# Interleaving the two latent projections (c_q and c_kv) at the start of the layer, chunk by chunk

A Trainium2 kernel in Tile, reviewed for correctness before it was run.

## The reference

~~~python
import math
import jax, jax.numpy as jnp
from jax import lax
import numpy as np
D_MODEL = 2048
BATCH = 1
SEQ = 256
DEPTH = 1
MLA_HEADS = 8
Q_LORA = 512
KV_LORA = 512
QK_NOPE = 128
QK_ROPE = 64
V_DIM = 128
ROPE_THETA = 10000.0
Q_BLOCK = 128
DIL_HEADS = 8
DIL_DIM = 128
DIL_PATTERNS = ((128, 1), (512, 4), (2048, 16))
DIL_BLOCK = 64
N_BRANCH = 2
D_FF = -(-8 * D_MODEL // (3 * 256)) * 256
RMS_EPS = 1e-6
NEG_INF = -1e30
D_IN = Q_LORA + KV_LORA + QK_ROPE + 3 * DIL_HEADS * DIL_DIM + N_BRANCH * D_MODEL
kernel_name = "hybrid_mla_dilated_gated_encoder"
def rms_norm(x, g):
    xf = x.astype(jnp.float32)
    y = xf * lax.rsqrt(jnp.mean(xf * xf, axis=-1, keepdims=True) + RMS_EPS)
    return (y * g.astype(jnp.float32)).astype(x.dtype)
def rope_tables(seq):
    inv = ROPE_THETA ** (-jnp.arange(0, QK_ROPE, 2, dtype=jnp.float32) / QK_ROPE)
    ang = jnp.arange(seq, dtype=jnp.float32)[:, None] * inv[None, :]
    return jnp.cos(ang), jnp.sin(ang)
def apply_rope(x, cos, sin):
    x1, x2 = jnp.split(x, 2, axis=-1)
    c = cos.astype(x.dtype)
    s = sin.astype(x.dtype)
    return jnp.concatenate([x1 * c - x2 * s, x1 * s + x2 * c], axis=-1)
def alibi_slopes(n_heads):
    return jnp.power(2.0, -8.0 * jnp.arange(1, n_heads + 1, dtype=jnp.float32) / n_heads)
def mla_attention(q_nope, q_rope, k_nope, k_rope, v):
    B, S, H, _ = q_nope.shape
    nq = S // Q_BLOCK
    scale = (QK_NOPE + QK_ROPE) ** -0.5
    def to_blocks(t):
        return jnp.moveaxis(t.reshape(B, nq, Q_BLOCK, *t.shape[2:]), 1, 0)
    def attend(blk):
        qn, qr = blk
        s = (jnp.einsum('bqhd,bkhd->bhqk', qn, k_nope, preferred_element_type=jnp.float32)
             + jnp.einsum('bqhd,bkd->bhqk', qr, k_rope, preferred_element_type=jnp.float32)) * scale
        p = jax.nn.softmax(s, axis=-1).astype(v.dtype)
        return jnp.einsum('bhqk,bkhd->bqhd', p, v)
    o = lax.map(attend, (to_blocks(q_nope), to_blocks(q_rope)))
    return jnp.moveaxis(o, 0, 1).reshape(B, S, H, v.shape[-1])
def strided_band_attention(q, k, v, slopes, n_side, dil):
    B, S, H, D = q.shape
    L = S // dil
    nb = -(-L // DIL_BLOCK)
    Lp = nb * DIL_BLOCK
    def to_sub(t):
        return t.reshape(B, L, dil, H, D).transpose(0, 2, 1, 3, 4)
    qs = jnp.pad(to_sub(q), ((0, 0), (0, 0), (0, Lp - L), (0, 0), (0, 0)))
    qs = qs.reshape(B, dil, nb, DIL_BLOCK, H, D)
    def windows(t):
        tp = jnp.pad(to_sub(t), ((0, 0), (0, 0), (DIL_BLOCK, DIL_BLOCK + Lp - L), (0, 0), (0, 0)))
        tb = tp.reshape(B, dil, nb + 2, DIL_BLOCK, H, D)
        return jnp.concatenate([tb[:, :, :-2], tb[:, :, 1:-1], tb[:, :, 2:]], axis=3)
    kw = windows(k)
    vw = windows(v)
    qi = jnp.arange(DIL_BLOCK)[:, None]
    kj = jnp.arange(3 * DIL_BLOCK)[None, :]
    delta = kj - DIL_BLOCK - qi
    kpos = (jnp.arange(nb)[:, None] - 1) * DIL_BLOCK + jnp.arange(3 * DIL_BLOCK)[None, :]
    valid = (jnp.abs(delta) <= n_side)[None] & ((kpos >= 0) & (kpos < L))[:, None, :]
    bias = -slopes[:, None, None] * (dil * jnp.abs(delta)).astype(jnp.float32)[None]
    s = jnp.einsum('bcnqhd,bcnkhd->bcnhqk', qs, kw, preferred_element_type=jnp.float32) * (D ** -0.5)
    s = jnp.where(valid[:, None], s + bias, NEG_INF)
    m = jnp.max(s, axis=-1, keepdims=True)
    p = jnp.exp(s - m)
    l = jnp.sum(p, axis=-1)
    o = jnp.einsum('bcnhqk,bcnkhd->bcnqhd', p.astype(v.dtype), vw).astype(jnp.float32)
    o = o / jnp.swapaxes(l, -1, -2)[..., None]
    lse = jnp.swapaxes(m[..., 0] + jnp.log(l), -1, -2)
    o = o.reshape(B, dil, Lp, H, D)[:, :, :L].transpose(0, 2, 1, 3, 4).reshape(B, S, H, D)
    lse = lse.reshape(B, dil, Lp, H)[:, :, :L].transpose(0, 2, 1, 3).reshape(B, S, H)
    return o, lse
def dilated_attention(q, k, v):
    slopes = alibi_slopes(q.shape[2])
    outs, lses = [], []
    for window, dil in DIL_PATTERNS:
        o, lse = strided_band_attention(q, k, v, slopes, window // (2 * dil), dil)
        outs.append(o)
        lses.append(lse)
    w = jax.nn.softmax(jnp.stack(lses), axis=0)
    o = sum(w[g][..., None] * outs[g] for g in range(len(DIL_PATTERNS)))
    return o.astype(v.dtype)
def hybrid_layer(x, cos, sin, g_mix, w_in, b_gate, g_cq, w_uq, g_ckv, w_ukv,
                 g_q_nope, g_q_rope, g_k_nope, g_k_rope, g_q_dil, g_k_dil,
                 w_o_mla, w_o_dil, w_o, g_ffn, w_gate_up, w_down):
    B, S, _ = x.shape
    h = rms_norm(x, g_mix)
    proj = h @ w_in
    dh = DIL_HEADS * DIL_DIM
    cuts = np.cumsum([Q_LORA, KV_LORA, QK_ROPE, dh, dh, dh]).tolist()
    c_q, c_kv, k_r, q_d, k_d, v_d, gate = jnp.split(proj, cuts, axis=-1)
    q = (rms_norm(c_q, g_cq) @ w_uq).reshape(B, S, MLA_HEADS, QK_NOPE + QK_ROPE)
    q_nope, q_rope = jnp.split(q, [QK_NOPE], axis=-1)
    q_nope = rms_norm(q_nope, g_q_nope)
    q_rope = apply_rope(rms_norm(q_rope, g_q_rope), cos[:, None, :], sin[:, None, :])
    kv = (rms_norm(c_kv, g_ckv) @ w_ukv).reshape(B, S, MLA_HEADS, QK_NOPE + V_DIM)
    k_nope, v_a = jnp.split(kv, [QK_NOPE], axis=-1)
    k_nope = rms_norm(k_nope, g_k_nope)
    k_rope = apply_rope(rms_norm(k_r, g_k_rope), cos, sin)
    o_a = mla_attention(q_nope, q_rope, k_nope, k_rope, v_a)
    y_a = o_a.reshape(B, S, MLA_HEADS * V_DIM) @ w_o_mla
    qd = rms_norm(q_d.reshape(B, S, DIL_HEADS, DIL_DIM), g_q_dil)
    kd = rms_norm(k_d.reshape(B, S, DIL_HEADS, DIL_DIM), g_k_dil)
    vd = v_d.reshape(B, S, DIL_HEADS, DIL_DIM)
    o_b = dilated_attention(qd, kd, vd)
    y_b = o_b.reshape(B, S, dh) @ w_o_dil
    g = jax.nn.sigmoid((gate + b_gate).astype(jnp.float32)).astype(x.dtype)
    g = g.reshape(B, S, N_BRANCH, D_MODEL)
    x = x + (g[:, :, 0] * y_a + g[:, :, 1] * y_b) @ w_o
    gt, up = jnp.split(rms_norm(x, g_ffn) @ w_gate_up, 2, axis=-1)
    return x + (jax.nn.silu(gt) * up) @ w_down
def setup_inputs(seed: int = 0) -> dict:
    key = jax.random.key(seed)
    ks = jax.random.split(key, 22)
    def dense(k, fan_in, fan_out):
        return jax.random.normal(k, (DEPTH, fan_in, fan_out), jnp.float32) * fan_in ** -0.5
    def gain(k, n):
        return 1.0 + 0.05 * jax.random.normal(k, (DEPTH, n), jnp.float32)
    return {
        "x": jax.random.normal(ks[0], (BATCH, SEQ, D_MODEL), jnp.float32),
        "g_mix": gain(ks[1], D_MODEL),
        "w_in": dense(ks[2], D_MODEL, D_IN),
        "b_gate": 0.02 * jax.random.normal(ks[3], (DEPTH, N_BRANCH * D_MODEL), jnp.float32),
        "g_cq": gain(ks[4], Q_LORA),
        "w_uq": dense(ks[5], Q_LORA, MLA_HEADS * (QK_NOPE + QK_ROPE)),
        "g_ckv": gain(ks[6], KV_LORA),
        "w_ukv": dense(ks[7], KV_LORA, MLA_HEADS * (QK_NOPE + V_DIM)),
        "g_q_nope": gain(ks[8], QK_NOPE),
        "g_q_rope": gain(ks[9], QK_ROPE),
        "g_k_nope": gain(ks[10], QK_NOPE),
        "g_k_rope": gain(ks[11], QK_ROPE),
        "g_q_dil": gain(ks[12], DIL_DIM),
        "g_k_dil": gain(ks[13], DIL_DIM),
        "w_o_mla": dense(ks[14], MLA_HEADS * V_DIM, D_MODEL),
        "w_o_dil": dense(ks[15], DIL_HEADS * DIL_DIM, D_MODEL),
        "w_o": dense(ks[16], D_MODEL, D_MODEL),
        "g_ffn": gain(ks[17], D_MODEL),
        "w_gate_up": dense(ks[18], D_MODEL, 2 * D_FF),
        "w_down": dense(ks[19], D_FF, D_MODEL),
    }
def reference(x, g_mix, w_in, b_gate, g_cq, w_uq, g_ckv, w_ukv,
              g_q_nope, g_q_rope, g_k_nope, g_k_rope, g_q_dil, g_k_dil,
              w_o_mla, w_o_dil, w_o, g_ffn, w_gate_up, w_down):
    cos, sin = rope_tables(x.shape[1])
    for i in range(DEPTH):
        x = hybrid_layer(x, cos, sin, g_mix[i], w_in[i], b_gate[i], g_cq[i], w_uq[i],
                         g_ckv[i], w_ukv[i], g_q_nope[i], g_q_rope[i], g_k_nope[i],
                         g_k_rope[i], g_q_dil[i], g_k_dil[i], w_o_mla[i], w_o_dil[i],
                         w_o[i], g_ffn[i], w_gate_up[i], w_down[i])
    return x
_drawn_inputs = setup_inputs
def setup_inputs(seed=0):
    import zlib
    import numpy as np
    out = dict(_drawn_inputs(seed))
    spreads = {}
    factors = {'g_mix': 3.71,
     'b_gate': 8.0,
     'g_cq': 8.0,
     'g_ckv': 8.0,
     'g_q_nope': 8.0,
     'g_q_rope': 8.0,
     'g_k_nope': 8.0,
     'g_k_rope': 8.0,
     'g_q_dil': 8.0,
     'g_k_dil': 8.0,
     'g_ffn': 7.393}
    for name, (base, spread) in spreads.items():
        noise = np.random.default_rng([zlib.crc32(name.encode()), seed]).standard_normal(out[name].shape)
        drawn = base * np.exp(spread * noise) if base else spread * noise
        out[name] = __import__('jax').numpy.asarray(drawn.astype(out[name].dtype))
    for name, factor in factors.items():
        out[name] = (out[name] * factor).astype(out[name].dtype)
    return out
~~~

## The kernel before

This version passed the check below.

~~~python
import math
from collections import deque
from contextlib import ExitStack
import numpy as np
import concourse.bass as bass
import concourse.tile as tile
from concourse import mybir
from concourse._compat import with_exitstack
from concourse.masks import make_identity
F32 = mybir.dt.float32
F32R = mybir.dt.float32r
AF = mybir.ActivationFunctionType
ALU = mybir.AluOpType
AX = mybir.AxisListType
PSUM = bass.MemoryType.PSUM
P = 128
S = 256
NT = S // P
DM = 2048
KD = DM // P
QL = 512
KVL = 512
H = 8
NOPE = 128
ROPE = 64
DFF = 5632
EPS = 1e-6
NEG = -1e30
PATTERNS = ((128, 1), (512, 4), (2048, 16))
MLA_SCALE = (NOPE + ROPE) ** -0.5
DIL_SCALE = 128 ** -0.5
OFF_B = QL + KVL
OFF_GATE = OFF_B + ROPE + 3 * H * 128
CK = 4
AHEAD = 2
PARTS = ((0, 3), (3, 5), (5, 7), (7, 9), (9, 11))
PRIO = 200
NPAIR = KD // 2
FAST = (2, 4, 6)
FAST_1 = FAST
EITHER = tuple(sorted(set(FAST) | set(FAST_1)))
class Job:
    def __init__(self, gen, after=()):
        self.gen, self.after, self.ready, self.done = gen, tuple(after), 0, False
    def runnable(self, step):
        return not self.done and self.ready <= step and all(a.done for a in self.after)
    def advance(self, step):
        try:
            gap = next(self.gen)
            self.ready = step + gap
        except StopIteration:
            self.done = True
    def finish(self, step):
        for a in self.after:
            a.finish(step)
        while not self.done:
            self.advance(step)
class Group:
    def __init__(self, w, c0, n, ks, lhs, evac, needs=None, sizes=None, fast=FAST):
        self.w, self.c0, self.n, self.ks = w, c0, n, ks
        self.lhs, self.evac, self.needs = lhs, evac, needs or {}
        self.sizes, self.fast = sizes, fast
class Quad:
    def __init__(self, group, i):
        self.group, self.i, self.fast = group, i, i in group.fast
        plain = [k for k in range(NPAIR) if k not in group.fast]
        self.first, self.last = i == plain[0], i == plain[-1]
        self.first_fast, self.last_fast = i == group.fast[0], i == group.fast[-1]
class Flag:
    def __init__(self):
        self.done = False
    def finish(self, step):
        assert self.done
    def advance(self, step):
        pass
@with_exitstack
def layer_kernel(ctx: ExitStack, tc: tile.TileContext, a: dict, out: bass.AP):
    nc = tc.nc
    cp = ctx.enter_context(tc.tile_pool(name="cp", bufs=1))
    tp = ctx.enter_context(tc.tile_pool(name="tp", bufs=28))
    xp = ctx.enter_context(tc.tile_pool(name="xp", bufs=3))
    wp = ctx.enter_context(tc.tile_pool(name="wp", bufs=6))
    sp = ctx.enter_context(tc.tile_pool(name="sp", bufs=4))
    psm = ctx.enter_context(tc.tile_pool(name="psm", bufs=2, space=PSUM))
    pss = ctx.enter_context(tc.tile_pool(name="pss", bufs=2, space=PSUM))
    in_order = ctx.enter_context(ExitStack())
    in_order.enter_context(tc.manual_schedule())
    def t4(shape, name, dt=F32):
        return tp.tile(shape, dt, name=name, tag="t4")
    def small(shape, name):
        return cp.tile(shape, F32, name=name)
    def w8(name):
        return wp.tile([P, 4, 512], F32R, name=name, tag="w8")
    held = {}
    spare = deque()
    def half_side(name):
        if not held:
            return side(name)[:, :512]
        spare.rotate(-1)
        return held["q"][spare[-1]]
    def hold_banks():
        for n in "AB":
            held[n] = psm.tile([P, NT, 512], F32, name=f"m{n}", tag="main")
        for n in "CD":
            held[n] = side(f"s{n}").rearrange("p (t n) -> p t n", t=NT)
        held["q"] = {m: held[n][:, i] for n, ms in (("A", (1, 6)), ("B", (7, 5)), ("C", (3, 2)), ("D", (4, 0)))
                     for i, m in enumerate(ms)}
        spare.extend((1, 6, 7, 5))
    def side(name):
        return pss.tile([P, 1024], F32, name=name, tag="side")
    def f32(ap):
        return ap.bitcast(F32)
    xd = a["x"][0].rearrange("(t p) d -> p t d", p=P)
    od = out[0].rearrange("(t p) d -> p t d", p=P)
    W = {n: a[n][0] for n in ("w_in", "w_uq", "w_ukv", "w_o_mla", "w_o_dil", "w_o", "w_gate_up", "w_down")}
    ident = small([P, P], "ident")
    make_identity(nc, ident)
    mhalf = small([P, 32], "mhalf")
    nc.gpsimd.memset(mhalf, -0.5)
    rows = [("g_cq", 4), ("g_ckv", 4), ("g_q_nope", 1), ("g_k_nope", 1), ("g_q_dil", 1), ("g_k_dil", 1), ("g_ffn", KD)]
    nrow = sum(n for _, n in rows)
    gmix_rows, grow = small([KD, P], "gmix_rows"), small([nrow, P], "grow")
    gmix, gcol = small([P, KD], "gmix"), small([P, nrow + 2], "gcol")
    gat, r0 = {}, 0
    for name, n in rows:
        gat[name] = r0
        r0 += n
    def load_rows():
        for name, n in rows:
            nc.gpsimd.dma_start(grow[gat[name]:gat[name] + n, :], a[name][0].rearrange("(k p) -> k p", p=P))
    xn = [t4([P, NT, 512], f"xn{c}") for c in range(4)]
    def load_x(lo, hi):
        nc.sync.dma_start(xn[lo // 512][:, :, lo % 512:(hi - 1) % 512 + 1], xd[:, :, lo:hi])
    nc.sync.dma_start(gmix_rows, a["g_mix"][0].rearrange("(k p) -> k p", p=P))
    load_x(0, 128)
    pg = side("pg")
    nc.tensor.transpose(pg[:, :KD], gmix_rows, ident[:KD, :KD])
    nc.scalar.copy(gmix, pg[:, :KD])
    gqk_mla, gqk_dil = gcol[:, nrow:nrow + 1], gcol[:, nrow + 1:nrow + 2]
    def job_gains():
        pg = side("pg2")
        nc.tensor.transpose(pg[:, :nrow], grow, ident[:nrow, :nrow])
        nc.scalar.copy(gcol[:, :nrow], pg[:, :nrow])
        nc.vector.tensor_mul(gqk_mla, gain("g_q_nope", 0), gain("g_k_nope", 0))
        nc.vector.tensor_mul(gqk_dil, gain("g_q_dil", 0), gain("g_k_dil", 0))
        return
        yield
    gains = Job(job_gains())
    def gain(name, k):
        if name == "g_mix":
            return gmix[:, k:k + 1]
        i = gat[name] + k
        return gcol[:, i:i + 1]
    def rstd_of(ss, d, name):
        n = math.prod(ss.shape[1:])
        v = small(list(ss.shape), name + "_v")
        r = small(list(ss.shape), name)
        nc.gpsimd.tensor_scalar(v, ss, 1.0 / d, EPS, op0=ALU.mult, op1=ALU.add)
        flat = (lambda z: z) if len(ss.shape) == 2 else (lambda z: z.rearrange("p a b -> p (a b)"))
        nc.gpsimd.tensor_tensor(flat(r), flat(v), mhalf[:, :n], op=ALU.pow)
        return r
    def split_evac(*parts):
        for hi, lo, ps, scale in parts:
            if scale is None:
                nc.scalar.copy(hi, ps)
            else:
                nc.scalar.activation(hi, ps, AF.Copy, scale=scale)
        for hi, lo, ps, scale in parts:
            if scale is None:
                nc.vector.tensor_sub(lo, ps, f32(hi))
            else:
                nc.vector.scalar_tensor_tensor(lo, ps, scale, f32(hi), op0=ALU.mult, op1=ALU.subtract)
    def split_pair(h, l, x):
        nc.scalar.copy(h, x)
        nc.vector.tensor_sub(l, x, f32(h))
    class Act:
        def __init__(self, name, nk):
            self.name, self.nk = name, nk
            self.h, self.l = {}, {}
        def tiles(self, q):
            if q not in self.h:
                self.h[q] = t4([P, 4, S], f"{self.name}h{q}", F32R)
                self.l[q] = t4([P, 4, S], f"{self.name}l{q}", F32R)
            return self.h[q], self.l[q]
        def __call__(self, k):
            return self.h[k // 4][:, k % 4, :], self.l[k // 4][:, k % 4, :]
    def transpose_in(act, k0, nk, src, gname=None):
        ps = side(f"tr_{act.name}{k0}").rearrange("p (k s) -> p k s", s=S)
        for k in range(nk):
            for t in range(NT):
                nc.tensor.transpose(ps[:, k, t * P:(t + 1) * P], src(t, k0 + k), ident)
        h, l = act.tiles(k0 // 4)
        o = k0 % 4
        if gname is None:
            split_evac((h[:, o:o + nk], l[:, o:o + nk], ps[:, :nk], None))
        else:
            split_evac(*((h[:, o + k], l[:, o + k], ps[:, k], gain(gname, k0 + k)) for k in range(nk)))
    xT = Act("xT", KD)
    def job_x(k0, nk):
        transpose_in(xT, k0, nk, lambda t, k: xn[k // 4][:, t, (k % 4) * P:(k % 4 + 1) * P], "g_mix")
        return
        yield
    xjobs, xjob_of = [], {}
    for k, nk in [(0, 1), (1, 1)] + [(k, 2) for k in range(2, KD, 2)]:
        xjobs.append(Job(job_x(k, nk)))
        for i in range(nk):
            xjob_of[k + i] = xjobs[-1]
    ssx = small([P, NT, 4], "ssx")
    st = {}
    def job_xstat():
        for c in range(4):
            sq = t4([P, NT, 512], f"sqx{c}")
            for t in range(NT):
                nc.scalar.activation(sq[:, t], xn[c][:, t], AF.Square, accum_out=ssx[:, t, c:c + 1])
            yield 2
        s2 = small([P, NT], "ssx2")
        nc.vector.tensor_reduce(s2, ssx, axis=AX.X, op=ALU.add)
        st["x"] = rstd_of(s2, DM, "rx")
    xstat = Job(job_xstat())
    jobs = deque()
    limited = deque()
    cT, latjob = {"cq": Act("cqT", 4), "ckv": Act("ckvT", 4)}, {}
    def job_lat(which, ps):
        c = t4([P, NT, 512], which)
        ss = small([P, NT], "ss" + which)
        sq = t4([P, NT, 512], "sq" + which)
        for t in range(NT):
            nc.vector.tensor_scalar_mul(c[:, t], ps[:, t], st["x"][:, t:t + 1])
            nc.scalar.activation(sq[:, t], c[:, t], AF.Square, accum_out=ss[:, t:t + 1])
        st[which] = rstd_of(ss, 512, "r" + which)
        yield 3
        transpose_in(cT[which], 0, 2, lambda t, k: c[:, t, k * P:(k + 1) * P], "g_" + which)
        yield 1
        transpose_in(cT[which], 2, 2, lambda t, k: c[:, t, k * P:(k + 1) * P], "g_" + which)
    def evac_lat(which):
        def evac(ps, step):
            latjob[which] = Job(job_lat(which, ps), [xstat, gains])
            latjob[which].ready = step + 2
            jobs.append(latjob[which])
        return evac
    pb = {}
    segs = (("kr", 0, ROPE), ("qd", ROPE, 1024), ("kd", ROPE + 1024, 1024), ("vd", ROPE + 2048, 1024))
    def seg_tile(n):
        if n not in pb:
            if n == "kr":
                st["kr_tile"] = small([P, NT, ROPE], "kr")
                pb[n] = [st["kr_tile"][:, t] for t in range(NT)]
            elif n == "vd":
                pb[n] = [[t4([P, 1024], f"{n}{t}{c}", F32R) for c in "hl"] for t in range(NT)]
            else:
                pb[n] = [t4([P, 1024], f"{n}{t}") for t in range(NT)]
        return pb[n]
    bdone = {}
    def evac_b(j):
        lo, hi = 448 * j, 448 * (j + 1)
        def evac(ps, step):
            for n, o, w in segs:
                b, e = max(lo, o), min(hi, o + w)
                if b < e:
                    dst = seg_tile(n)
                    rs = [(ps[:, t, b - lo:e - lo], st["x"][:, t:t + 1]) for t in range(NT)]
                    if n == "vd":
                        split_evac(*((dst[t][0][:, b - o:e - o], dst[t][1][:, b - o:e - o], *rs[t]) for t in range(NT)))
                    else:
                        for t, (src, r) in enumerate(rs):
                            nc.scalar.activation(dst[t][:, b - o:e - o], src, AF.Copy, scale=r)
                    if e == o + w:
                        bdone[n].done = True
        return evac
    for n in ("kr", "qd", "kd", "vd"):
        bdone[n] = Flag()
    mla = {}
    def evac_uq(p):
        def evac(ps, step):
            mla["qk", p] = t4([P, 2, NT, 2, NOPE], f"qk{p}")
            mla["r", p] = t4([P, 4, NT, 2, ROPE], f"aux{p}")
            v = ps[:, :, :384].rearrange("p t (h d) -> p t h d", h=2)
            for t in range(NT):
                r = st["cq"][:, t:t + 1]
                nc.scalar.activation(mla["qk", p][:, 0, t], v[:, t, :, :NOPE], AF.Copy, scale=r)
                nc.vector.tensor_scalar_mul(mla["r", p][:, 0, t], v[:, t, :, NOPE:], r)
        return evac
    def evac_ukv(p):
        def evac(ps, step):
            mla["v", p] = t4([P, 2, NT, 2, 128], f"v{p}", F32R)
            v = ps.rearrange("p t (h d) -> p t h d", h=2)
            rs = [st["ckv"][:, t:t + 1] for t in range(NT)]
            for t in range(NT):
                nc.scalar.activation(mla["qk", p][:, 1, t], v[:, t, :, :NOPE], AF.Copy, scale=rs[t])
            split_evac(*((mla["v", p][:, 0, t], mla["v", p][:, 1, t], v[:, t, :, NOPE:], rs[t]) for t in range(NT)))
            attn["mla", p].ready = step + 1
            limited.append(attn["mla", p])
        return evac
    cosd = small([P, NT, ROPE], "cosd")
    sind = small([P, NT, ROPE], "sind")
    gr = small([P, 2, ROPE], "gr")
    rt = small([P, 4, NT, ROPE], "rt")
    tab = {}
    def load_late():
        nc.sync.dma_start(cosd, a["cosd"].rearrange("(t p) d -> p t d", p=P))
        nc.sync.dma_start(sind, a["sind"].rearrange("(t p) d -> p t d", p=P))
        for i, n in enumerate(("g_q_rope", "g_k_rope")):
            src = a[n][0]
            nc.sync.dma_start(gr[:, i, :], bass.AP(tensor=src.tensor, offset=src.offset, ap=[[0, P], [1, ROPE]]))
            for m, tb in enumerate((cosd, sind)):
                nc.vector.tensor_mul(rt[:, 2 * i + m], tb, gr[:, i, None, :].to_broadcast([P, NT, ROPE]))
    def rope(x, A, B, nh, i):
        c = rt[:, 2 * i, :, None, :].to_broadcast([P, NT, nh, ROPE])
        s = rt[:, 2 * i + 1, :, None, :].to_broadcast([P, NT, nh, ROPE])
        nc.vector.tensor_mul(A, x, c)
        nc.vector.tensor_mul(B, x, s)
        h = ROPE // 2
        nc.vector.tensor_sub(x[..., :h], A[..., :h], B[..., h:])
        nc.vector.tensor_add(x[..., h:], B[..., :h], A[..., h:])
    krT = {}
    def job_prep_kr():
        kr = st["kr_tile"]
        ss = small([P, NT], "ss_kr")
        sq = small([P, NT, ROPE], "sq_kr")
        for t in range(NT):
            nc.scalar.activation(sq[:, t], kr[:, t], AF.Square, accum_out=ss[:, t:t + 1])
        r = rstd_of(ss, ROPE, "r_kr")
        yield 2
        aux = t4([P, 4, NT, 2, ROPE], "auxk")
        x = aux[:, 0, :, :1]
        for t in range(NT):
            nc.vector.tensor_scalar_mul(x[:, t, 0], kr[:, t], r[:, t:t + 1])
        rope(x, aux[:, 1, :, :1], aux[:, 2, :, :1], 1, 1)
        km = t4([P, NT, 2, 128], "krm")
        nc.gpsimd.memset(km, 0.0)
        nc.vector.tensor_copy(km[:, :, 0, :ROPE], x[:, :, 0])
        nc.vector.tensor_copy(km[:, :, 1, ROPE:], x[:, :, 0])
        yield 2
        ps = side("krps").rearrange("p (v s) -> p v s", s=S)
        for v in range(2):
            for t in range(NT):
                nc.tensor.transpose(ps[:, v, t * P:(t + 1) * P], km[:, t, v], ident)
        krT["h"] = cp.tile([P, 2, S], F32R, name="krTh")
        krT["l"] = cp.tile([P, 2, S], F32R, name="krTl")
        split_evac((krT["h"], krT["l"], ps[:, :2], None))
    prep = {"kr": Job(job_prep_kr(), [bdone["kr"]])}
    oT = {"mla": Act("oaT", H), "dil": Act("obT", H)}
    def mm3(ps, ah, al, bh, bl, first, last):
        nc.tensor.matmul(ps, ah, bh, start=first, stop=False)
        nc.tensor.matmul(ps, ah, bl, start=False, stop=False)
        nc.tensor.matmul(ps, al, bh, start=False, stop=last)
    def job_attn(kind, p):
        h0 = 2 * p
        nm = f"{kind}{p}"
        if kind == "mla":
            qk, aux = mla["qk", p], mla["r", p]
            ss, v, r = (small([P, 12], f"{nm}{c}") for c in ("ss", "vv", "rr"))
            sq = t4([P, 2, NT, 2, NOPE], nm + "sq")
            for c in range(2):
                nc.scalar.activation(sq[:, c], qk[:, c], AF.Square)
            nc.scalar.activation(aux[:, 1], aux[:, 0], AF.Square)
            nc.vector.tensor_reduce(ss[:, :8], sq.rearrange("p c t h d -> p (c t h) d"), axis=AX.X, op=ALU.add)
            nc.vector.tensor_reduce(ss[:, 8:], aux[:, 1].rearrange("p t h d -> p (t h) d"), axis=AX.X, op=ALU.add)
            for b, e, d in ((0, 8, NOPE), (8, 12, ROPE)):
                nc.gpsimd.tensor_scalar(v[:, b:e], ss[:, b:e], 1.0 / d, EPS, op0=ALU.mult, op1=ALU.add)
            nc.gpsimd.tensor_tensor(r, v, mhalf[:, :12], op=ALU.pow)
            yield 2
            z = qk.rearrange("p c t h d -> p (c t h) d")
            nc.vector.tensor_mul(z, z, r[:, :8, None].to_broadcast([P, 8, NOPE]))
            z = aux[:, 0].rearrange("p t h d -> p (t h) d")
            nc.vector.tensor_mul(z, z, r[:, 8:, None].to_broadcast([P, 4, ROPE]))
            rope(aux[:, 0], aux[:, 1], aux[:, 2], 2, 0)
            yield 2
            q, k = ([qk[:, c, t] for t in range(NT)] for c in range(2))
            g, sc = gqk_mla, MLA_SCALE
            vh, vl = ([mla["v", p][:, c, t] for t in range(NT)] for c in range(2))
        else:
            q, k = ([z.rearrange("p (h d) -> p h d", h=H)[:, h0:h0 + 2] for z in pb[n]] for n in ("qd", "kd"))
            vh, vl = ([pb["vd"][t][c].rearrange("p (h d) -> p h d", h=H)[:, h0:h0 + 2] for t in range(NT)]
                      for c in range(2))
            g = gqk_dil
        ps = side(nm + "qk").rearrange("p (c h s) -> p c h s", c=2, h=2)
        for c, z in enumerate((q, k)):
            for e in range(2):
                for t in range(NT):
                    nc.tensor.transpose(ps[:, c, e, t * P:(t + 1) * P], z[t][:, e], ident)
        qh, ql = t4([P, 2, 2, S], nm + "qkh", F32R), t4([P, 2, 2, S], nm + "qkl", F32R)
        split_evac((qh[:, 0], ql[:, 0], ps[:, 0], g), (qh[:, 1], ql[:, 1], ps[:, 1], None))
        yield 1
        if kind == "mla":
            pr = side(nm + "r")
            for t in range(NT):
                nc.tensor.transpose(pr[:, t * P:(t + 1) * P], aux[:, 0, t].rearrange("p h d -> p (h d)"), ident)
            rhl = sp.tile([P, 2, S], F32R, name=nm + "rhl", tag="rhl", bufs=2)
            split_evac((rhl[:, 0], rhl[:, 1], pr[:, :S], None))
        else:
            A = t4([P, 2, NT, S], nm + "A")
            for e in range(2):
                slope = 2.0 ** (-8.0 * (h0 + e + 1) / H)
                nc.vector.scalar_tensor_tensor(A[:, e], tab["t"][:, 0], -slope, tab["t"][:, 1],
                                               op0=ALU.mult, op1=ALU.add)
        yield 1
        ps = side(nm + "s").rearrange("p (h t s) -> p h t s", h=2, t=NT)
        for e in range(2):
            for t in range(NT):
                s = slice(t * P, (t + 1) * P)
                mm3(ps[:, e, t], qh[:, 0, e, s], ql[:, 0, e, s], qh[:, 1, e], ql[:, 1, e], True, kind != "mla")
                if kind == "mla":
                    mm3(ps[:, e, t], rhl[:, 0, s], rhl[:, 1, s], krT["h"][:, e], krT["l"][:, e], False, True)
        pr = t4([P, 4, S], nm + "p")
        sv = ps.rearrange("p h t s -> p (h t) s")
        mx = sp.tile([P, 4, 4], F32, name=nm + "mx", tag="mx")
        if kind == "mla":
            src, esc = sv, sc
        else:
            for e in range(2):
                for t in range(NT):
                    nc.vector.scalar_tensor_tensor(pr[:, 2 * e + t], sv[:, 2 * e + t], st["rqd"][:, t, h0 + e:h0 + e + 1],
                                                   A[:, e, t], op0=ALU.mult, op1=ALU.add)
            src, esc = pr, 1.0
        nc.vector.tensor_reduce(mx[:, 0], src, axis=AX.X, op=ALU.max)
        nc.vector.tensor_scalar_mul(mx[:, 1], mx[:, 0], -esc)
        yield 1
        for i in range(4):
            nc.scalar.activation(pr[:, i], src[:, i], AF.Exp, bias=mx[:, 1, i:i + 1], scale=esc,
                                 accum_out=mx[:, 2, i:i + 1])
        yield 1
        nc.vector.reciprocal(mx[:, 3], mx[:, 2])
        nc.vector.tensor_mul(pr, pr, mx[:, 3, :, None].to_broadcast([P, 4, S]))
        yield 2
        ps = side(nm + "pt").rearrange("p (h c s) -> p h c s", h=2, c=2)
        for e in range(2):
            for c in range(2):
                for t in range(NT):
                    nc.tensor.transpose(ps[:, e, c, t * P:(t + 1) * P], pr[:, 2 * e + t, c * P:(c + 1) * P], ident)
        th, tl = t4([P, 2, 2, S], nm + "th", F32R), t4([P, 2, 2, S], nm + "tl", F32R)
        split_evac((th, tl, ps, None))
        yield 2
        ps = side(nm + "o").rearrange("p (h s) -> p h s", s=S)
        for e in range(2):
            for c in range(2):
                mm3(ps[:, e], vh[c][:, e], vl[c][:, e], th[:, e, c], tl[:, e, c], c == 0, c == 1)
        oh, ol = oT[kind].tiles(p // 2)
        o = (p % 2) * 2
        split_evac((oh[:, o:o + 2], ol[:, o:o + 2], ps[:, :2], None))
    def job_prep_dil(n):
        z = [t.rearrange("p (h d) -> p h d", h=H) for t in pb[n]]
        ss = small([P, NT, H], "ss_" + n)
        for t in range(NT):
            sq = t4([P, H, 128], f"sq_{n}{t}")
            nc.scalar.activation(sq, z[t], AF.Square)
            nc.vector.tensor_reduce(ss[:, t], sq, axis=AX.X, op=ALU.add)
            yield 1
        r = rstd_of(ss, 128, "r_" + n)
        yield 2
        if n == "qd":
            st["rqd"] = small([P, NT, H], "rqd")
            nc.vector.tensor_scalar_mul(st["rqd"], r, DIL_SCALE)
        else:
            for t in range(NT):
                nc.vector.tensor_mul(z[t], z[t], r[:, t, :, None].to_broadcast([P, H, 128]))
                yield 1
    for n in ("qd", "kd"):
        prep[n] = Job(job_prep_dil(n), [bdone[n]])
    attn = {}
    for p in range(4):
        attn["mla", p] = Job(job_attn("mla", p), [prep["kr"], gains])
        attn["dil", p] = Job(job_attn("dil", p), [prep["qd"], prep["kd"], bdone["vd"]])
    g0, tj, mT, gbias = {}, {}, Act("mT", KD), {}
    mjobs = {}
    def load_bias(c):
        b = sp.tile([P, 512], F32, name=f"bias{c}", tag="bias", bufs=2)
        src = a["b_gate"][0]
        nc.sync.dma_start(b, bass.AP(tensor=src.tensor, offset=src.offset + c * 512, ap=[[0, P], [1, 512]]))
        gbias[c] = b
    def gate_evac(ps, c, name):
        z = t4([P, NT, 512], name)
        for t in range(NT):
            nc.vector.scalar_tensor_tensor(z[:, t], ps[:, t], st["x"][:, t:t + 1], gbias[c], op0=ALU.mult, op1=ALU.add)
        return z
    def evac_g0(j):
        def evac(ps, step):
            g0[j] = gate_evac(ps, j, f"g0_{j}")
        return evac
    def evac_ya(j):
        def evac(ps, step):
            nc.scalar.activation(g0[j], g0[j], AF.Sigmoid)
            nc.vector.tensor_mul(g0[j], ps, g0[j])
        return evac
    def evac_g1(j):
        def evac(ps, step):
            tj[j] = gate_evac(ps, 4 + j, f"g1_{j}")
            nc.scalar.activation(tj[j], tj[j], AF.Sigmoid)
        return evac
    def evac_yb(j):
        def evac(ps, step):
            nc.vector.tensor_mul(tj[j], ps, tj[j])
            nc.vector.tensor_add(tj[j], tj[j], g0[j])
            def job():
                transpose_in(mT, 4 * j, 4, lambda t, k: tj[j][:, t, (k % 4) * P:(k % 4 + 1) * P])
                return
                yield
            mjobs[j] = Job(job())
            mjobs[j].ready = step + 2
            jobs.append(mjobs[j])
        return evac
    x1, hP, hjobs, xres = {}, {}, {}, {}
    ss2 = small([P, NT, 4], "ss2")
    def load_xres(j):
        xres[j] = t4([P, NT, 512], f"xres{j}")
        nc.sync.dma_start(xres[j], xd[:, :, j * 512:(j + 1) * 512])
    hq = {}
    def job_h(i):
        ps = half_side(f"tr_h{i}").rearrange("p (k s) -> p k s", s=S)
        for k in range(2):
            f = 2 * i + k
            for t in range(NT):
                nc.tensor.transpose(ps[:, k, t * P:(t + 1) * P], x1[f // 4][:, t, (f % 4) * P:(f % 4 + 1) * P], ident)
        g = [gain("g_ffn", 2 * i + k) for k in range(2)]
        if i not in EITHER:
            hP[i] = t4([P, 2, 2, S], f"hP{i}", F32R)
            split_evac(*((hP[i][:, 0, k], hP[i][:, 1, k], ps[:, k], g[k]) for k in range(2)))
        else:
            v, l, h = (t4([P, 8, P], f"{n}{i}", d) for n, d in (("hs", F32), ("hsl", F32R), ("hsh", F32R)))
            nc.scalar.activation(v[:, 0:8:7], ps[:, 0].rearrange("p (t s) -> p t s", t=NT), AF.Copy, scale=g[0])
            nc.scalar.activation(v[:, 1:3], ps[:, 1].rearrange("p (t s) -> p t s", t=NT), AF.Copy, scale=g[1])
            nc.vector.tensor_sub(v[:, 3], v[:, 7], v[:, 2])
            nc.vector.tensor_sub(v[:, 4], v[:, 7], v[:, 0])
            nc.vector.tensor_sub(v[:, 5], v[:, 0], v[:, 3])
            nc.vector.tensor_sub(v[:, 6], v[:, 1], v[:, 5])
            split_pair(h, l, v)
            hq[i] = (h, l)
        return
        yield
    def evac_wo(j):
        def evac(ps, step):
            x1[j] = t4([P, NT, 512], f"x1_{j}")
            nc.vector.tensor_add(x1[j], ps, xres[j])
            sq = t4([P, NT, 512], f"sq1_{j}")
            for t in range(NT):
                nc.scalar.activation(sq[:, t], x1[j][:, t], AF.Square, accum_out=ss2[:, t, j:j + 1])
            for i in (2 * j, 2 * j + 1):
                hjobs[i] = Job(job_h(i))
                hjobs[i].ready = step + 2
                jobs.append(hjobs[i])
            if j == 3:
                s = small([P, NT], "ss2s")
                nc.vector.tensor_reduce(s, ss2, axis=AX.X, op=ALU.add)
                st["2"] = rstd_of(s, DM, "r2")
        return evac
    sg, hidT, djobs = {}, {}, {}
    def evac_fast(q):
        bank, z, u = held["q"], t4([P, NT, 512], f"z{q.group.c0}"), t4([P, NT, 512], f"u{q.group.c0}")
        add, sub = nc.vector.tensor_add, nc.vector.tensor_sub
        with tc.high_priority(offset=PRIO):
            nc.scalar.copy(u[:, 0], bank[1])
            sub(z[:, 0], bank[6], u[:, 0])
            add(u[:, 1], bank[7], z[:, 0])
            add(z[:, 1], bank[5], u[:, 1])
            add(z[:, 0], bank[5], z[:, 0])
        q.group.zu = z, u
    def evac_pair(half, i, last):
        def evac(zu, step):
            q = held["q"]
            z, u = zu
            add, sub = nc.vector.tensor_add, nc.vector.tensor_sub
            with tc.high_priority(offset=PRIO):
                add(z[:, 1], q[0], z[:, 1])
                add(z[:, 0], q[3], z[:, 0])
                add(u[:, 0], q[2], u[:, 0])
                sub(u[:, 1], q[4], u[:, 1])
            r = st["2"]
            for t in range(NT):
                nc.scalar.activation(z[:, t], z[:, t], AF.Silu, scale=r[:, t:t + 1])
            for t in range(NT):
                nc.vector.scalar_tensor_tensor(z[:, t], u[:, t], r[:, t:t + 1], z[:, t], op0=ALU.mult, op1=ALU.mult)
            def job():
                ps = held["D" if last else "A"].rearrange("p t (k s) -> p (t k) s", s=S)
                for k in range(4):
                    for t in range(NT):
                        nc.tensor.transpose(ps[:, k, t * P:(t + 1) * P], z[:, t, k * P:(k + 1) * P], ident)
                h, l = hidT[half].tiles(i)
                split_evac((h, l, ps, None))
                return
                yield
            djobs[half, i] = Job(job())
            djobs[half, i].ready = step + 2
            jobs.append(djobs[half, i])
        return evac
    def evac_down(half, j):
        def evac(ps, step):
            nc.vector.tensor_add(x1[j], ps, x1[j])
            if half == len(PARTS) - 1:
                nc.sync.dma_start(od[:, :, j * 512:(j + 1) * 512], x1[j])
        return evac
    def evac_last(ps, t):
        for c in range(t + 1):
            w = 512 // (t + 1)
            s = slice(w * c, w * (c + 1))
            nc.vector.tensor_add(x1[3][:, t, s], ps[:, s], x1[3][:, t, s])
            (nc.scalar if c else nc.sync).dma_start(od[:, t, 1536 + w * c:1536 + w * (c + 1)], x1[3][:, t, s])
    groups = []
    need_x = {k: (lambda k=k: [xjob_of[k]]) for k in range(KD)}
    def g_in(c0, n, evac, needs=None, sizes=None):
        groups.append(Group(W["w_in"], c0, n, range(KD), xT, evac, needs or need_x, sizes))
    def g_b(j):
        g_in(OFF_B + 448 * j, 448, evac_b(j))
    g_in(0, 512, evac_lat("cq"), sizes=[1, 1])
    g_in(512, 512, evac_lat("ckv"))
    g_b(0)
    for j in range(4):
        groups.append(Group(W["w_uq"], 384 * j, 384, range(4), cT["cq"], evac_uq(j), {0: lambda: [latjob["cq"]]}))
        groups.append(Group(W["w_ukv"], 512 * j, 512, range(4), cT["ckv"], evac_ukv(j), {0: lambda: [latjob["ckv"]]}))
        g_b(j + 1)
    g_b(5)
    g_b(6)
    for j in range(4):
        g_in(OFF_GATE + 512 * j, 512, evac_g0(j))
    def out_mla(j):
        groups.append(Group(W["w_o_mla"], 512 * j, 512, range(H), oT["mla"], evac_ya(j),
                            {k: (lambda k=k: [attn["mla", k // 2]]) for k in range(H)}))
    def out_dil(j):
        groups.append(Group(W["w_o_dil"], 512 * j, 512, range(H), oT["dil"], evac_yb(j),
                            {k: (lambda k=k: [attn["dil", k // 2]]) for k in range(H)}))
    for j in range(4):
        out_mla(j)
        g_in(OFF_GATE + 2048 + 512 * j, 512, evac_g1(j))
        if j:
            out_dil(j - 1)
    out_dil(3)
    for j in range(4):
        groups.append(Group(W["w_o"], 512 * j, 512, range(KD), mT, evac_wo(j),
                            {k: (lambda k=k: [mjobs[k // 4]]) for k in range(KD)}))
    ffn_at = len(groups)
    for half, (j0, j1) in enumerate(PARTS):
        js = range(j0, j1)
        hidT[half] = Act(f"hid{half}", 4 * len(js))
        for i, j in enumerate(js):
            needs = {k: (lambda k=k: [hjobs[k]]) for k in range(NPAIR)}
            fast = FAST_1 if half and not i else FAST
            needs[2] = lambda: list(hjobs.values())
            if i:
                needs[2] = lambda half=half, i=i: [djobs[half, i - 1]]
            groups.append(Group(W["w_gate_up"], 512 * j, 1024, range(NPAIR), None, evac_pair(half, i, i == len(js) - 1), needs, None, fast))
        for j in range(4):
            wd = W["w_down"][js[0] * 512:(js[-1] + 1) * 512]
            groups.append(Group(wd, 512 * j, 512, range(4 * len(js)), hidT[half], evac_down(half, j),
                                {k: (lambda k=k, half=half: [djobs[half, k // 4]]) for k in range(4 * len(js))}))
    chunks, steps = [], []
    def add_chunk(gi, ks, q=None):
        g = groups[gi]
        c = len(chunks)
        chunks.append((g, gi, ks, q))
        if q:
            steps.append((c, ks, ks[0] == g.ks[0], ks[-1] == g.ks[-1]))
            return
        for o in range(0, len(ks), 2):
            sub = ks[o:o + 2]
            steps.append((c, sub, sub[0] == g.ks[0], sub[-1] == g.ks[-1]))
    def chunk_ks(g, gi):
        ks, sizes, r = list(g.ks), list(g.sizes or []), []
        while ks:
            n = sizes.pop(0) if sizes else CK if gi >= ffn_at else CK // 2
            r.append(ks[:n])
            ks = ks[n:]
        return r
    gi = 0
    while gi < len(groups):
        g = groups[gi]
        if g.n == 1024:
            for i in g.ks:
                add_chunk(gi, [i], Quad(g, i))
        elif gi >= ffn_at:
            for two in (gi, gi + 2):
                for a_, b_ in zip(chunk_ks(groups[two], two), chunk_ks(groups[two + 1], two)):
                    if two + 2 == len(groups):
                        continue
                    add_chunk(two, a_)
                    add_chunk(two + 1, b_)
            if two + 2 == len(groups):
                for e in (two, two + 1):
                    for ks in chunk_ks(groups[e], e):
                        add_chunk(e, ks)
            gi += 3
        else:
            for ks in chunk_ks(g, gi):
                add_chunk(gi, ks)
        gi += 1
    xt, parts, raws, gps = {}, {}, {}, {}
    first_step = {}
    for i, (c, _, _, _) in enumerate(steps):
        first_step.setdefault(chunks[c][1], i)
    early = {}
    def load(c):
        g, gi, ks, q = chunks[c]
        t = xt[c] = xp.tile([P, 4, 512], F32, name=f"x{c}", tag="x")
        if q:
            for kk in range(2):
                if q.fast and kk == 0:
                    for n in range(2):
                        src = g.w[2 * q.i * P:(2 * q.i + 1) * P, n * DFF + g.c0:n * DFF + g.c0 + 512]
                        nc.sync.dma_start(t[:, 1 - n], src)
                    continue
                src = g.w[(2 * q.i + kk) * P:(2 * q.i + kk + 1) * P].rearrange("p (n f) -> p n f", n=2)
                nc.sync.dma_start(t[:, 2 * kk:2 * kk + 2], src[:, :, g.c0:g.c0 + 512])
            return
        if gi == 0 and c:
            load_x(ks[0] * P, (ks[-1] + 1) * P)
            if ks[-1] == KD - 1:
                load_rows()
        for o in range(0, len(ks), 2):
            sub = ks[o:o + 2]
            src = g.w[sub[0] * P:(sub[-1] + 1) * P, g.c0:g.c0 + g.n]
            nc.sync.dma_start(t[:, o:o + len(sub), :g.n], src.rearrange("(k p) n -> p k n", p=P))
    def split_fast(c):
        x = xt[c]
        rh, rl, r = (t4([P, 2, 512], f"{n}{c}", F32R) for n in ("rh", "rl", "r"))
        split_pair(rh, rl, x[:, 2:4])
        split_pair(r[:, 0], r[:, 1], x[:, 0])
        add = nc.vector.tensor_add
        add(x[:, :2], x[:, 1:2].to_broadcast([P, 2, 512]), x[:, 0:3:2])
        add(x[:, 2], x[:, 0], x[:, 2])
        add(x[:, 3], x[:, 2], x[:, 3])
        raws[c] = {1: (r[:, 0], r[:, 1]), 3: (rh[:, 0], rl[:, 0]), 2: (rh[:, 1], rl[:, 1])}
    def split(c):
        g, gi, ks, q = chunks[c]
        if q and q.fast and c not in raws:
            split_fast(c)
        t = xt.pop(c)
        h = w8(f"wh{c}")
        h, l = (h, w8(f"wl{c}")) if gi >= ffn_at else (h[:, :2], h[:, 2:])
        s = (slice(None), slice(0, 4 if q else len(ks)), slice(0, 512 if q else g.n))
        split_pair(h[s], l[s], t[s])
        if q and q.fast:
            parts[c] = raws.pop(c) | {m: (h[:, n], l[:, n]) for n, m in enumerate((5, 7, 6, 4))}
        else:
            parts[c] = (h, l)
    def needs_of(i):
        c, ks, _, _ = steps[i]
        g = chunks[c][0]
        return [j for k in ks if k in g.needs for j in g.needs[k]()]
    FACTOR = {1: 0, 2: 1, 4: 2, 5: 3, 7: 4, 6: 5, 3: 6}
    BLOCK = {(0, 0): 0, (0, 1): 7, (1, 0): 1, (1, 1): 2}
    PLAIN = {(0, 0): 3, (0, 1): 2, (1, 0): 0, (1, 1): 4}
    def products_quad(c):
        q = chunks[c][3]
        bank, w = held["q"], parts.pop(c)
        if not q.fast:
            h, l = w
            def factors(kk, t):
                if q.i in EITHER:
                    return (z[:, BLOCK[kk, t]] for z in hq[q.i])
                return (hP[q.i][:, e, kk, t * P:(t + 1) * P] for e in range(2))
            for t, n in ((1, 0), (0, 0), (0, 1), (1, 1)):
                m = PLAIN[t, n]
                for kk in range(2):
                    mm3(bank[m], *factors(kk, t), h[:, 2 * kk + n], l[:, 2 * kk + n],
                        q.first and kk == 0, q.last and kk == 1)
        else:
            h, l = hq[q.i]
            for m in (1, 6, 7, 5, 3, 2, 4):
                f = FACTOR[m]
                mm3(bank[m], h[:, f], l[:, f], *w[m], q.first_fast and m in (1, 5, 6, 7), q.last_fast and m in (1, 5, 6, 7))
        if q.last_fast:
            evac_fast(q)
        return getattr(q.group, "zu", None)
    DOWN = "ABCA"
    def products(i):
        c, ks, first, last = steps[i]
        g, gi, allks, q = chunks[c]
        if q:
            return products_quad(c)
        final = gi == len(groups) - 1
        if first and gi < ffn_at:
            ps = psm.tile([P, NT, 512], F32, name=f"g{gi}", tag="main")
            gps[gi] = [ps, ps[:, 0], ps[:, 1]]
        elif first:
            ps = held[DOWN[g.c0 // 512]]
            gps[gi] = [ps, ps[:, 0], ps[:, 1]]
        ps = gps[gi]
        h, l = parts[c]
        if ks[-1] == allks[-1]:
            del parts[c]
        def products_of(t, k):
            ah, al = g.lhs(k)
            n, s = k - allks[0], slice(t * P, (t + 1) * P)
            mm3(ps[1 + t][:, :g.n], ah[:, s], al[:, s], h[:, n, :g.n], l[:, n, :g.n], k == g.ks[0], k == g.ks[-1])
        if final and last:
            for t in range(NT):
                for k in ks:
                    products_of(t, k)
                evac_last(ps[1 + t], t)
        else:
            for k in ks:
                for t in range(NT):
                    products_of(t, k)
        return ps[0]
    names = [g.evac.__qualname__ for g in groups]
    def gidx(fn_name, nth=0):
        return [i for i, n in enumerate(names) if f".{fn_name}." in n][nth]
    def at(gi, fn, ahead=8):
        early.setdefault(max(0, first_step[gi] - ahead), []).append(fn)
    at(gidx("evac_b"), load_late)
    def load_tab():
        tab["t"] = t4([P, 2, NT, S], "tab").rearrange("p c t s -> p c (t s)")
        nc.sync.dma_start(tab["t"].rearrange("p c (t s) -> p c t s", t=NT),
                          a["tab"].rearrange("c (t p) s -> p c t s", p=P))
    at(gidx("evac_b", 5), load_tab)
    for j in range(4):
        at(gidx("evac_g0", j), lambda j=j: load_bias(j))
        at(gidx("evac_g1", j), lambda j=j: load_bias(4 + j))
        at(gidx("evac_wo", j), lambda j=j: load_xres(j))
    after_evac = {}
    after_evac[gidx("evac_b", 0)] = lambda: jobs.append(prep["kr"])
    after_evac[gidx("evac_b", 6)] = lambda: limited.extend(attn["dil", p] for p in range(4))
    n = len(chunks)
    ahead = {"load": 0, "split": 0}
    def loads(to):
        while ahead["load"] < min(to, n):
            load(ahead["load"])
            ahead["load"] += 1
    def splits(to):
        while ahead["split"] < min(to, n):
            c = ahead["split"]
            loads(c + 1)
            if c + 1 < n and chunks[c + 1][3] and chunks[c + 1][3].fast and c + 1 not in raws:
                loads(c + 2)
                split_fast(c + 1)
            split(c)
            ahead["split"] += 1
    loads(3)
    xjobs[0].finish(0)
    splits(1)
    xjobs[1].finish(0)
    splits(2)
    jobs.extend((gains, xstat))
    gains.ready = 8
    xstat.ready = 2
    for i, (c, ks, first, last) in enumerate(steps):
        g, gi, allks, q = chunks[c]
        if first and gi == ffn_at - 2:
            in_order.close()
        for fn in early.get(i, ()):
            fn()
        if ks[0] == allks[0]:
            loads(c + AHEAD + 2)
        if i + 1 < len(steps) and gi == 0:
            for j in needs_of(i + 1):
                j.finish(i)
        for j in needs_of(i):
            j.finish(i)
        if ks[0] == allks[0]:
            ahead_of = c + AHEAD + 1 + (gi < ffn_at - 1)
            splits(ahead_of)
            loads(ahead_of + 2)
        if gi == ffn_at and not held:
            hold_banks()
        ps = products(i)
        if last and gi < len(groups) - 1:
            g.evac(ps, i)
            if gi in after_evac:
                after_evac[gi]()
            for nme in ("qd", "kd"):
                if bdone[nme].done and prep[nme] not in jobs and not prep[nme].done and nme not in st:
                    st[nme] = True
                    jobs.append(prep[nme])
        ran = 0
        while jobs and jobs[0].done:
            jobs.popleft()
        for j in list(jobs):
            if ran < 1 and j.runnable(i):
                j.advance(i)
                ran += 1
        while limited and limited[0].done:
            limited.popleft()
        for j in list(limited)[:2]:
            if ran < 1 and j.runnable(i):
                j.advance(i)
                ran += 1
    assert not any(not j.done for j in jobs) and not limited
_INS = ["x", "g_mix", "w_in", "b_gate", "g_cq", "w_uq", "g_ckv", "w_ukv", "g_q_nope", "g_q_rope", "g_k_nope",
        "g_k_rope", "g_q_dil", "g_k_dil", "w_o_mla", "w_o_dil", "w_o", "g_ffn", "w_gate_up", "w_down"]
def _tables():
    f = np.float32
    inv = np.power(f(10000.0), -np.arange(0, ROPE, 2, dtype=f) / f(ROPE)).astype(f)
    ang = np.arange(S, dtype=f)[:, None] * inv[None, :]
    cos, sin = np.cos(ang).astype(f), np.sin(ang).astype(f)
    d = np.abs(np.arange(S)[:, None] - np.arange(S)[None, :])
    count = np.zeros((S, S), np.int64)
    for window, dil in PATTERNS:
        count += (d % dil == 0) & (d // dil <= window // (2 * dil))
    logc = np.where(count > 0, np.log(np.maximum(count, 1).astype(np.float64)), NEG).astype(f)
    return {
        "cosd": np.concatenate([cos, cos], 1),
        "sind": np.concatenate([sin, sin], 1),
        "tab": np.stack([d.astype(f), logc]),
    }
def kernel(**inputs):
    import concourse.bacc as _bacc
    from concourse.bass_utils import run_bass_kernel_spmd as _run
    nc = _bacc.Bacc("TRN2", target_bir_lowering=False, num_devices=1)
    arrays, args = {}, {}
    given = {n: np.ascontiguousarray(inputs[n]) for n in _INS} | _tables()
    for name, arr in given.items():
        arrays[f"in_{name}_dram"] = arr
        args[name] = nc.dram_tensor(f"in_{name}_dram", arr.shape, mybir.dt.from_np(arr.dtype), kind="ExternalInput").ap()
    out = nc.dram_tensor("out_0_dram", (1, S, DM), F32, kind="ExternalOutput").ap()
    with tile.TileContext(nc) as tc:
        layer_kernel(tc, args, out)
    r = _run(nc, [arrays], core_ids=[0])
    return r.results[0]["out_0_dram"]
~~~

## The change

The first two projection groups both read the transposed input `xT`. The change issues their weight chunks alternately, so each freshly transposed slice of x feeds two groups' matmuls while the rest of x is still arriving. Both groups take the `[1, 1]` opening chunk sizes so that their chunk lists pair up. The latent evacuation jobs become ready at once, which frees both PSUM accumulators before the next projection group starts, and the second x transpose moves into the main loop's look-ahead.

~~~diff
--- before.py
+++ after.py
@@ -234,9 +234,9 @@
         transpose_in(cT[which], 2, 2, lambda t, k: c[:, t, k * P:(k + 1) * P], "g_" + which)
     def evac_lat(which):
         def evac(ps, step):
             latjob[which] = Job(job_lat(which, ps), [xstat, gains])
-            latjob[which].ready = step + 2
+            latjob[which].ready = step
             jobs.append(latjob[which])
         return evac
     pb = {}
     segs = (("kr", 0, ROPE), ("qd", ROPE, 1024), ("kd", ROPE + 1024, 1024), ("vd", ROPE + 2048, 1024))
@@ -600,9 +600,9 @@
         groups.append(Group(W["w_in"], c0, n, range(KD), xT, evac, needs or need_x, sizes))
     def g_b(j):
         g_in(OFF_B + 448 * j, 448, evac_b(j))
     g_in(0, 512, evac_lat("cq"), sizes=[1, 1])
-    g_in(512, 512, evac_lat("ckv"))
+    g_in(512, 512, evac_lat("ckv"), sizes=[1, 1])
     g_b(0)
     for j in range(4):
         groups.append(Group(W["w_uq"], 384 * j, 384, range(4), cT["cq"], evac_uq(j), {0: lambda: [latjob["cq"]]}))
         groups.append(Group(W["w_ukv"], 512 * j, 512, range(4), cT["ckv"], evac_ukv(j), {0: lambda: [latjob["ckv"]]}))
@@ -676,8 +676,13 @@
                 for e in (two, two + 1):
                     for ks in chunk_ks(groups[e], e):
                         add_chunk(e, ks)
             gi += 3
+        elif gi == 0:
+            for a_, b_ in zip(chunk_ks(g, 0), chunk_ks(groups[1], 1)):
+                add_chunk(0, a_)
+                add_chunk(1, b_)
+            gi = 1
         else:
             for ks in chunk_ks(g, gi):
                 add_chunk(gi, ks)
         gi += 1
@@ -824,10 +829,8 @@
             split(c)
             ahead["split"] += 1
     loads(3)
     xjobs[0].finish(0)
-    splits(1)
-    xjobs[1].finish(0)
     splits(2)
     jobs.extend((gains, xstat))
     gains.ready = 8
     xstat.ready = 2
@@ -838,9 +841,9 @@
         for fn in early.get(i, ()):
             fn()
         if ks[0] == allks[0]:
             loads(c + AHEAD + 2)
-        if i + 1 < len(steps) and gi == 0:
+        if i + 1 < len(steps) and gi < 2:
             for j in needs_of(i + 1):
                 j.finish(i)
         for j in needs_of(i):
             j.finish(i)
~~~

## The check

The check is the build for the chip, then a run in the instruction-level simulator with its race detector on. The run must end, and the outputs must be finite and agree with the reference within bounds. The ways it can end:

A. it passes
B. a data race: two accesses to the same memory (SBUF, PSUM or DRAM) that nothing orders, a PSUM bank conflict among them
C. a semaphore race: a wait that different increments can meet, or an increment or clear that is not ordered with a wait and can change what the wait sees
D. deadlock or hang: instructions wait on each other for ever, whether the build finds the cycle, the simulator stops, or the run times out
E. NaN or inf turns up in an output or on the way
F. wrong values: finite, but they differ from the reference by more than the check allows
G. a read of memory that was never written or still holds another tile's data, or an access out of bounds
H. the build refuses the kernel: no space, an operand or instruction that the hardware rules do not allow, or a check of the builder such as low-precision accumulation
I. the chip stops the program with an error

## The review, before the run

**New order.** `chunk_ks` gives nine chunks for each of groups 0 and 1: k = [0], [1], [2,3], … [14,15]. The `zip` therefore loses nothing, and `gi = 1` followed by `gi += 1` resumes at group 2. Group 0 owns chunks 0, 2, 4, …, 16 and group 1 owns 1, 3, …, 17. Each chunk is one step, so step i works on chunk i.

**PSUM accumulators.** Each `g{gi}` tile of tag "main" is 4 KiB per partition, or two banks. Two of them plus two "side" tiles fill the eight banks that the Trainium skill's PSUM page gives. Each accumulation chain has its own bank per t, so interleaved starts cannot clear each other. Safe.

**Release of the accumulators.** Group 0 ends at step 16 and group 1 at step 17. With `ready = step`, the cq job scales its `ps` at step 16. It then yields 3, so the ckv job runs at step 17. Group 2 takes its slot at step 18, after the cq read in program order. No slot cycle.

**Weight buffers.** At step c the code runs `splits(c+4)` and `loads(c+6)`. Load c+5 reuses the slot of x chunk c+2, which is already split. Six `w8` slots cover the chunks ahead. Safe.

**xjobs.** Each is finished one step before its chunk through `gi < 2`. k=1 comes with chunk 2 (`loads(3)`), k=2,3 with chunk 4 (by step 0) and k=4,5 with chunk 6 (by step 1). Safe.

**Jobs timed by step number: least trust.** x columns after the first 128 arrive only as a side effect of group 0's weight loads: `if gi == 0 and c: load_x(...)`. The gain rows arrive only with the last of those: `if ks[-1] == KD - 1: load_rows()`. Interleaving halves the rate at which group 0's chunks are reached. `gains.ready = 8` and `xstat.ready = 2` are unchanged, and neither job lists a load in `after`.

By the time jobs run at step i, chunks 0 to i+5 have been loaded.

- Step 2: xstat reads `xn[0]`, k 0–3, last chunk 4. Loaded through chunk 7, fine.
- Step 4: it reads `xn[1]`, k 4–7, last chunk 8. Loaded through chunk 9, fine.
- Step 6: it reads all 512 columns of `xn[2]`, k 8–11, which need chunks 10 and 12. Only chunks through 11 are loaded, so columns 256–511 are unwritten when the Square with `accum_out` is issued.
- Step 8: `gains` comes first in `jobs` and is runnable. It transposes `grow`. `load_rows` runs with chunk 16, which is first loaded at step 11. No part of `grow` has been written.
- Step 9: xstat reads `xn[3]`, k 12–15, which needs chunk 16. Only chunks through 14 are loaded.

In the old order k=[14,15] was chunk 8, loaded at step 3, so the same readiness numbers were safe.

Dependency tracking cannot repair this. The reads precede the DMAs in code order, so the DMAs become later writers that wait for the reads. That also means no data race: the order is enforced, but it is the wrong order.

**Consequence.** `grow` has had no write at all when it is read, and half of `xn[2]` is unwritten. If execution continues, never-written bytes are NaN. They would enter `ssx`, hence `st["x"]`, and also `gcol`, which scales the latents, the q/k factors and the FFN input. The fault is a read before the first write. It may be reported as such or surface as NaN.

**Numerics and semaphores.** The arithmetic is otherwise unchanged, and no semaphores are written by hand.

Chances: A 2%, B 2%, C 1%, D 5%, E 23%, F 2%, G 59%, H 5%, I 1%.

Forecast: G

## The result

The version read memory that it had not written, or went out of bounds.

~~~text
RuntimeError: Attempt to read data for sbuf tensor xn2_91 (id: 14) accessed memory that's partially uninitialized
~~~

## The repair

A later version passed the same check. Against the failing version:

~~~diff
--- before.py
+++ after.py
@@ -212,7 +212,7 @@
             sq = t4([P, NT, 512], f"sqx{c}")
             for t in range(NT):
                 nc.scalar.activation(sq[:, t], xn[c][:, t], AF.Square, accum_out=ssx[:, t, c:c + 1])
-            yield 2
+            yield 4
         s2 = small([P, NT], "ssx2")
         nc.vector.tensor_reduce(s2, ssx, axis=AX.X, op=ALU.add)
         st["x"] = rstd_of(s2, DM, "rx")
@@ -235,7 +235,8 @@
     def evac_lat(which):
         def evac(ps, step):
             latjob[which] = Job(job_lat(which, ps), [xstat, gains])
-            latjob[which].ready = step
+            xstat.finish(step)
+            latjob[which].advance(step)
             jobs.append(latjob[which])
         return evac
     pb = {}
@@ -506,25 +507,26 @@
         nc.sync.dma_start(xres[j], xd[:, :, j * 512:(j + 1) * 512])
     hq = {}
     def job_h(i):
-        ps = half_side(f"tr_h{i}").rearrange("p (k s) -> p k s", s=S)
-        for k in range(2):
-            f = 2 * i + k
-            for t in range(NT):
-                nc.tensor.transpose(ps[:, k, t * P:(t + 1) * P], x1[f // 4][:, t, (f % 4) * P:(f % 4 + 1) * P], ident)
-        g = [gain("g_ffn", 2 * i + k) for k in range(2)]
-        if i not in EITHER:
-            hP[i] = t4([P, 2, 2, S], f"hP{i}", F32R)
-            split_evac(*((hP[i][:, 0, k], hP[i][:, 1, k], ps[:, k], g[k]) for k in range(2)))
-        else:
-            v, l, h = (t4([P, 8, P], f"{n}{i}", d) for n, d in (("hs", F32), ("hsl", F32R), ("hsh", F32R)))
-            nc.scalar.activation(v[:, 0:8:7], ps[:, 0].rearrange("p (t s) -> p t s", t=NT), AF.Copy, scale=g[0])
-            nc.scalar.activation(v[:, 1:3], ps[:, 1].rearrange("p (t s) -> p t s", t=NT), AF.Copy, scale=g[1])
-            nc.vector.tensor_sub(v[:, 3], v[:, 7], v[:, 2])
-            nc.vector.tensor_sub(v[:, 4], v[:, 7], v[:, 0])
-            nc.vector.tensor_sub(v[:, 5], v[:, 0], v[:, 3])
-            nc.vector.tensor_sub(v[:, 6], v[:, 1], v[:, 5])
-            split_pair(h, l, v)
-            hq[i] = (h, l)
+        with tc.high_priority(offset=PRIO if i >= 4 else 0):
+            ps = half_side(f"tr_h{i}").rearrange("p (k s) -> p k s", s=S)
+            for k in range(2):
+                f = 2 * i + k
+                for t in range(NT):
+                    nc.tensor.transpose(ps[:, k, t * P:(t + 1) * P], x1[f // 4][:, t, (f % 4) * P:(f % 4 + 1) * P], ident)
+            g = [gain("g_ffn", 2 * i + k) for k in range(2)]
+            if i not in EITHER:
+                hP[i] = t4([P, 2, 2, S], f"hP{i}", F32R)
+                split_evac(*((hP[i][:, 0, k], hP[i][:, 1, k], ps[:, k], g[k]) for k in range(2)))
+            else:
+                v, l, h = (t4([P, 8, P], f"{n}{i}", d) for n, d in (("hs", F32), ("hsl", F32R), ("hsh", F32R)))
+                nc.scalar.activation(v[:, 0:8:7], ps[:, 0].rearrange("p (t s) -> p t s", t=NT), AF.Copy, scale=g[0])
+                nc.scalar.activation(v[:, 1:3], ps[:, 1].rearrange("p (t s) -> p t s", t=NT), AF.Copy, scale=g[1])
+                nc.vector.tensor_sub(v[:, 3], v[:, 7], v[:, 2])
+                nc.vector.tensor_sub(v[:, 4], v[:, 7], v[:, 0])
+                nc.vector.tensor_sub(v[:, 5], v[:, 0], v[:, 3])
+                nc.vector.tensor_sub(v[:, 6], v[:, 1], v[:, 5])
+                split_pair(h, l, v)
+                hq[i] = (h, l)
         return
         yield
     def evac_wo(j):
@@ -832,7 +834,7 @@
     xjobs[0].finish(0)
     splits(2)
     jobs.extend((gains, xstat))
-    gains.ready = 8
+    gains.ready = 14
     xstat.ready = 2
     for i, (c, ks, first, last) in enumerate(steps):
         g, gi, allks, q = chunks[c]
~~~

## Which parts matter

Each of these was run through the same check:

- the repair without its part at lines 238 to 238 (from `latjob[which].ready = step`) of the failing version: passed the check
- the repair without its part at lines 509 to 527 (from `ps = half_side(f"tr_h{i}").rearrange("p (k s) -> p k s", s=S)`) of the failing version: passed the check
- only the part of the repair at lines 215 to 215 (from `yield 2`) of the failing version: produced NaN or inf ("NonfiniteError: pg2_307 has 3584 nan elements, 100%")
- the repair without its part at lines 835 to 835 (from `gains.ready = 8`) of the failing version: produced NaN or inf ("NonfiniteError: pg2_307 has 3584 nan elements, 100%")
- only the part of the repair at lines 238 to 238 (from `latjob[which].ready = step`) of the failing version: read memory that it had not written, or went out of bounds, as before
- only the part of the repair at lines 509 to 527 (from `ps = half_side(f"tr_h{i}").rearrange("p (k s) -> p k s", s=S)`) of the failing version: read memory that it had not written, or went out of bounds, as before

## Why

**The fault.** Two readers at the start of the layer are timed by step number, and the change slowed the loads they rely on. The statistics job reads a whole 512-column tile of x in `nc.scalar.activation(sq[:, t], xn[c][:, t], AF.Square, ...)` and advances on `yield 2`. The gain job transposes `grow` at `gains.ready = 8`. Neither lists a load in `after`. The x columns after the first 128 arrive only through `if gi == 0 and c: load_x(...)`, and the rows of `grow` only with group 0's chunk whose `ks[-1] == KD - 1`.

**The arithmetic.** After the `zip`, group 0 owns the even chunks and each chunk is one step. At step c of this region, `splits(c+4)` followed by `loads(c+6)` leaves chunks 0 to c+5 loaded.

- `xstat` runs at step 2 on `xn[0]` and at step 4 on `xn[1]`. Both are fully loaded by then.
- At step 6 it reads `xn[2]`, k 8 to 11. Columns 0–255 come with chunk 10 (k 8, 9) and columns 256–511 with chunk 12 (k 10, 11). Only chunks through 11 are loaded; chunk 12 first comes at step 7.

So half the tile has no earlier write. That is the message: `xn2_91` "accessed memory that's partially uninitialized". In the old order k = 14, 15 was chunk 8, loaded at step 3, and the same `yield 2` was harmless.

**A second fault behind it.** At step 8 the gain job transposes `grow`, but `load_rows()` runs with chunk 16, first loaded at step 11. With `yield 4` alone the check ended in "pg2_307 has 3584 nan elements, 100%". `nrow` is 4+4+1+1+1+1+16 = 28, and 128 × 28 = 3584: every transposed gain was read before any was loaded.

**What cures it.**

- `yield 4` moves the read of `xn[1]` to step 6 and that of `xn[2]` to step 10, when chunks through 15 are loaded. Alone, it replaced the first message with the second. The repair without it was not run; by the count above, step 6 would fail as before.
- `gains.ready = 14` puts the transpose where chunks through 19 are loaded. Without it the rest of the repair still gave NaN, so it is needed. It also takes step 14's single job turn, so the read of `xn[3]` falls at step 15.

Both place the reads behind the loads in code order, so they cure the fault and do not merely silence the check. They remain step counts: another change of chunk order could break them again.

**What has nothing to do with it.**

- The `evac_lat` change (`xstat.finish(step)` and `latjob[which].advance(step)`): the repair passed without it, and alone it failed as before. It acts at steps 16 and 17, after the bad reads.
- The `tc.high_priority` block in `job_h`: likewise passed without it and failed alone. It belongs to the FFN input.

The two needed lines together without both other parts were not run.

**Not settled.** The evidence does not say why a wholly unwritten `grow` showed as NaN in `pg2` while the half-written `xn2` was refused at the read.

## On a chip

It would do harm on a chip too: the read of `xn[2]` is issued before the DMA that fills its second half, and the transpose of `grow` before the DMAs that fill it, so they would take whatever bytes lay there and give a wrong norm and wrong gains. This rests on the order in the code; no chip run is shown.

## The review in hindsight

The review was right, and the deciding step was counting loaded chunks against the step at which each job runs. "Interleaving halves the rate at which group 0's chunks are reached" led to "only chunks through 11 are loaded, so columns 256–511 are unwritten". That is the tile and the partial extent the tool reported.

It also found the `grow` read at step 8 against a load first made at step 11, which the run with only `yield 4` confirmed. The remark that the fault "may be reported as such or surface as NaN" matched both forms the tool gave. Its point that dependency tracking makes the late DMA wait for the read, so that this is no data race, kept the letter right. No real flaw stands out.

## What to carry to other kernels

When a change reorders or interleaves work, look for readers scheduled by a step or trip number and recount, for each, which loads have been issued by then. A load made as a side effect of another loop's progress moves when that loop's order moves. After the first uninitialised read is found, count the remaining timed readers too: here removing one exposed another, which showed as NaN instead of a refused read.
